# A change to a kernel

A Trainium2 kernel in raw Bass. Each change is traced through the code before it is run; then its result is given, and at the end why.

## The inputs

From the reference program:

~~~python
D_MODEL = 1024
BATCH = 1
SEQ = 256
DEPTH = 2
EPS = 1e-6
ROPE_THETA = 10000.0
D_FF = 2816
GDN_HEADS = 4
GDN_DK = 128
GDN_DV = 128
GDN_CONV = 4
GDN_CHUNK = 64
RET_HEADS = 4
RET_DK = 64
RET_DV = 128
RET_CHUNK = 64
DIL_HEADS = 4
DIL_DH = 128
DIL_PATTERNS = ((128, 1), (512, 4), (2048, 16))
DIFF_HEADS = 4
DIFF_DK = 64
DIFF_DV = 128
Q_BLOCK = 128
GDN_QK_W = GDN_HEADS * GDN_DK
GDN_V_W = GDN_HEADS * GDN_DV
GDN_CONV_W = 2 * GDN_QK_W + GDN_V_W
RET_QK_W = RET_HEADS * RET_DK
RET_V_W = RET_HEADS * RET_DV
IN0_SPLITS = (GDN_CONV_W, GDN_V_W, GDN_HEADS, GDN_HEADS, RET_QK_W, RET_QK_W, RET_V_W, RET_V_W)
IN0_W = sum(IN0_SPLITS)
MIX0_W = GDN_V_W + RET_V_W
DIL_W = DIL_HEADS * DIL_DH
DIFF_QK_W = DIFF_HEADS * 2 * DIFF_DK
DIFF_V_W = DIFF_HEADS * DIFF_DV
IN1_SPLITS = (DIL_W, DIL_W, DIL_W, DIFF_QK_W, DIFF_QK_W, DIFF_V_W)
IN1_W = sum(IN1_SPLITS)
MIX1_W = DIL_W + DIFF_V_W
N_EVEN = (DEPTH + 1) // 2
N_ODD = DEPTH // 2
MIX_WIDTH = 1024
A_GROUPS = 4
CHUNK = 128
def setup_inputs(seed=0):
    out = dict(first_inputs(seed))
    for name, value in second_inputs(seed + 1).items():
        if name != "x":
            out[name + "_2"] = value
    return out
def setup_inputs(seed=0):
    import zlib
    import numpy as np
    out = dict(_drawn_inputs(seed))
    spreads = {}
    factors = {'l1_lambda_k1': 8.271,
     'l1_lambda_k2': 7.46,
     'sgu_ln_b_2': 3.824,
     'rwkv_w2_2': 3.825,
     'nsa_cmp_pos_k_2': 8.0,
     'moe_router_b_2': 4.307,
     'l0_ffn2_norm': 2.779,
     'l1_ffn2_norm': 2.936,
     'rwkv_k_k_2': 2.763,
     'rwkv_gn_b_2': 3.156,
     'nsa_cmp_pos_v_2': 2.91,
     'l1_ffn1_norm': 4.294,
     'l1_mix_norm': 3.362,
     'l1_diff_norm': 3.317}
    for name, (base, spread) in spreads.items():
        noise = np.random.default_rng([zlib.crc32(name.encode()), seed]).standard_normal(out[name].shape)
        drawn = base * np.exp(spread * noise) if base else spread * noise
        out[name] = jnp.asarray(drawn.astype(out[name].dtype))
    for name, factor in factors.items():
        out[name] = (out[name] * factor).astype(out[name].dtype)
    return out
~~~

## The kernel

This version passes the check below. Parts that the changes do not touch are left out, as marked.

~~~python
import math
from contextlib import ExitStack
import numpy as np
import concourse.bass as bass
from concourse import mybir
F32 = mybir.dt.float32
F32R = mybir.dt.float32r
BF16 = mybir.dt.bfloat16
ACT = mybir.ActivationFunctionType
ALU = mybir.AluOpType
AX = mybir.AxisListType
P = 128
SEQ, D_MODEL, D_FF = 256, 1024, 2816
TT = SEQ // P
KT = D_MODEL // P
EXPERTS, D_EXPERT = 8, 1408
EPS = 1e-6
STEP = 3 * D_MODEL
COLS = STEP // KT
# ... lines 20 to 26 left out
NETWORK = [("ffn", 0), ("delta", 1), ("ffn", 2), ("ffn", 3), ("attention", 4), ("ffn", 5), ("final", 0),
           ("rwkv", 6), ("ffn", 7), ("sparse", 8), ("moe", 9), ("final", 1)]
FF_STEPS, EXPERT_STEPS = D_FF // P, D_EXPERT // P
OUT_STEPS = -(-D_MODEL // COLS)
# ... lines 31 to 34 left out
STEPS = {"ffn": FF_STEPS, "moe": EXPERTS * EXPERT_STEPS + 1, "final": 0, "delta": DELTA_T + DELTA_K + OUT_STEPS,
# ... lines 36 to 39 left out
        self.at, self.width = {}, 0
# ... lines 41 to 56 left out
class Progress:
    def __init__(self, marks, sem, name):
        self.marks, self.sem, self.name, self.n = marks, sem, name, 0
    def __call__(self, label=None):
# ... lines 61 to 66 left out
class Stage:
    def __init__(self, marks, sems, name):
        self.tensor, self.vector, self.scalar, self.pool = (
            sems.setdefault(f"{name}_{e}", Progress(marks, None, f"{name}_{e}"))
            for e in ("tensor", "vector", "scalar", "pool"))
STAGES = ("norm", "ffn", "delta", "attention", "rwkv", "sparse", "moe", "proj", "inverse")
def network_kernel(nc, x_in, stream, columns_in, rows_in, tables_in, gains_in, out, marks):
    ctx = ExitStack()
    with ctx:
        def sb(name, shape):
            return ctx.enter_context(nc.sbuf_tensor(name, shape, F32))
        def sem(name):
            return ctx.enter_context(nc.semaphore(name))
        ring = sb("ring", [P, SLOTS, STEP])
        X = sb("X", [P, TT, D_MODEL])
        hT_hi, hT_lo = (ctx.enter_context(nc.sbuf_tensor(n, [P, KT, SEQ], F32R)) for n in ("hT_hi", "hT_lo"))
        O = sb("O", [P, TT, D_MODEL])
# ... lines 84 to 87 left out
        rms = sb("rms", [P, TT])
        rstd = sb("rstd", [P, TT])
# ... lines 90 to 96 stand in the diff
                self.own, self.taken = ExitStack(), 0
                return self
            def __exit__(self, *error):
                self.own.close()
            def __call__(self, name, shape, dtype=F32):
                self.taken += 4 * math.prod(shape[1:])
                return self.own.enter_context(nc.sbuf_tensor(name, shape, dtype))
            def beyond_split(self, name):
                left = 4 * 4 * STEP - self.taken
                if left > 0:
                    self(name, [P, left // 4])
        with Arena() as take:
            w_hi, w_lo = (take(n, [P, 2, STEP], F32R) for n in ("w_hi", "w_lo"))
            silu, gated = (take(n, [P, 2, SEQ]) for n in ("silu", "gated"))
            act_hi, act_lo = (take(n, [P, 2, SEQ], F32R) for n in ("act_hi", "act_lo"))
            gain_row = take("gain_row", [P, D_MODEL])
            fT_hi, fT_lo = (take(n, [P, KT, SEQ], F32R) for n in ("fT_hi", "fT_lo"))
        def col(name):
            return columns[:, COLUMN[name]]
        def row(name):
            return rows[:, ROW[name]]
        def table(name):
            return tables[:, TABLE[name]]
        def wide(ap, n):
            return ap.unsqueeze(len(ap.shape)).to_broadcast(list(ap.shape) + [n])
        def over(ap, n):
            return ap.unsqueeze(1).to_broadcast([ap.shape[0], n, ap.shape[1]])
        ident, ones = table("ident"), table("ones")
        eps, ln_eps, gn_eps, two_eps = (table("eps")[:, i:i + 1] for i in range(4))
# ... lines 126 to 128 left out
        hi_last_ready = sem("hi_last_ready")
        lo_ready = sem("lo_ready")
        lo_last_ready = sem("lo_last_ready")
# ... lines 132 to 135 left out
        ffn_silu_ready = sem("ffn_silu_ready")
        ffn_gated = sem("ffn_gated")
        row_loaded = sem("gain_row_loaded")
        ffn_act_ready = sem("ffn_act_ready")
        stored = sem("out_stored")
        progress = {}
# ... lines 142 to 144 left out
        for name, one in progress.items():
            one.sem = sem(name)
        first_loaded, loaded = progress["first_loaded"].sem, progress["loaded"].sem
        norm, ffn, delta, attn = (stages[n] for n in ("norm", "ffn", "delta", "attention"))
        rwkv, sparse, moe, proj, inverse = (stages[n] for n in ("rwkv", "sparse", "moe", "proj", "inverse"))
        def after(label):
            name, n = marks.get(label, ("norm_tensor", 1))
            return progress[name].sem, n
        bank_of, bank_order = {}, []
        def open_bank(pe, label):
            n = len(bank_order)
            bank_of[label] = n % 8
            bank_order.append(label)
            if n >= 8 and bank_order[n - 8] is not None:
                pe.wait_ge(*after(f"used {bank_order[n - 8]}"))
            return psum[:, n % 8, :]
# ... lines 161 to 169 left out
        def bank(label):
            return psum[:, bank_of[label], :]
        first_step, total = [], 0
        for kind, _ in NETWORK:
            first_step.append(total)
            total += STEPS[kind]
        moe_first = total - sum(STEPS[kind] for kind, _ in NETWORK if kind == "moe")
# ... lines 177 to 180 left out
        def split_hi(act, g, gv, parts=range(3), freed=None):
# ... lines 182 to 191 left out
        def split_lo(dve, g, gv, parts=range(2)):
            k = in_ring(g, g)[0]
            for i in parts:
                dve.wait_ge(hi_ready, 2 * gv + i + 1)
                dve.tensor_tensor(part(w_lo, g, i), ring[:, k, i * PART:(i + 1) * PART], part(w_hi, g, i).bitcast(F32), ALU.subtract) \
                   .then_inc(lo_ready, 1)
        def split_lo_last(pool, g, gv):
            k = in_ring(g, g)[0]
            pool.wait_ge(hi_last_ready, gv + 1)
            pool.tensor_tensor(part(w_lo, g, 2), ring[:, k, 2 * PART:STEP], part(w_hi, g, 2).bitcast(F32), ALU.subtract) \
                .then_inc(lo_last_ready, 1)
# ... lines 203 to 205 left out
        def three_passes(pe, out_, w, x, first, last):
            pe.matmul(out_, w[0], x[0], start=first, stop=False, skip_group_check=True)
            pe.matmul(out_, w[0], x[1], start=False, stop=False, skip_group_check=True)
            return pe.matmul(out_, w[1], x[0], start=False, stop=last, skip_group_check=True)
        idle_w = ident.bitcast(BF16)[:, 0:P]
        idle_x = ident.bitcast(BF16).unsqueeze(1).to_broadcast([P, 2, 2 * P])
        def keep_warm(pe, bank_, n):
            for _ in range(n):
                pe.matmul(bank_.rearrange("p (o c) -> p o c", o=2), idle_w, idle_x, start=True, stop=True, skip_group_check=True)
# ... lines 215 to 228 left out
        def gain_of(n):
            return columns[:, KT * NETWORK[n][1]:KT * (NETWORK[n][1] + 1)]
# ... lines 231 to 245 left out
        def norm_turned_scalar(act, n):
            for t, q in places(KT, range(TT)):
                act.wait_ge(*after(f"norm {n} turn {t} {q}"))
                src = bank(f"norm {n} turn {t} {q}")
                for k in range(4):
                    act.activation(hT_hi[normed(t, q, k)], src[:, k * P:(k + 1) * P], ACT.Copy, scale=gain_of(n)[:, q + k:q + k + 1]) \
                       .then_inc(*norm.scalar(f"norm {n} hi {t} {q}"))
        def norm_tensor(pe, n):
            turn_tensor(pe, f"norm {n}", norm, KT, [f"norm {n} xn {t}" for t in range(TT)], warm=(4, 0))
# ... lines 255 to 314 left out
        def turn_tensor(pe, name, stage, tiles, sources, ts=range(TT), warm=(0, 0)):
# ... lines 316 to 328 left out
        def turn_vector(dve, name, stage, tiles, ts=range(TT)):
# ... lines 330 to 335 left out
        def turn_scalar(act, name, stage, tiles, ts=range(TT)):
# ... lines 337 to 339 left out
        def wait_hT(eng, name, t=TT - 1, k=KT - 1):
            eng.wait_ge(*after(f"{name} hT {t} {k - k % 4}"))
# ... lines 342 to 355 left out
        def proj_tensor(pe, name, g0, kinds, source, tiles=KT, between={}, after_first=None, warm=0, after_tile={}, keep_last=False):
# ... lines 357 to 391 left out
        def proj_copies_scalar(act, name, at, kinds, place, between={}, ahead=False):
            g0 = first_step[at]
            act.wait_ge(*after(f"norm {at} rstd"))
            for n, (s, kind, j) in enumerate(proj_tiles(kinds)):
# ... lines 396 to 399 left out
                if owner(n, kind) == 0:
                    act.wait_ge(*after(f"{name} {s} {j}"))
                    (dst, src), = place(s, j, bank(f"{name} {s} {j}"))
                    act.activation(dst, src, ACT.Copy, scale=rstd[:, j:j + 1]).then_inc(*proj.scalar(f"used {name} {s} {j}"))
        def proj_copies_vector(dve, name, at, kinds, place, between={}, ahead=False):
# ... lines 405 to 429 left out
        def wait_proj(eng, name, kinds, steps=range(99)):
            tiles = [(owner(n, kind), s, j) for n, (s, kind, j) in enumerate(proj_tiles(kinds)) if s in steps]
            for mine in range(2):
                for _, s, j in [x for x in tiles if x[0] == mine][-1:]:
                    eng.wait_ge(*after(f"used {name} {s} {j}"))
        def out_tensor(pe, name, at, tiles=KT, after_first=None, warm=0):
            g0, into_ffn = first_step[at] + STEPS[NETWORK[at][0]] - OUT_STEPS, NETWORK[at + 1][0] == "ffn"
# ... lines 437 to 454 stand in the diff
                head_scalar(act, at + 1, (0,))
                split_hi(act, g0 + OUT_STEPS, g0 + OUT_STEPS, freed=f"{name} out {OUT_STEPS - 2} {TT - 1}")
                head_scalar(act, at + 1, (1, 2))
# ... lines 458 to 467 stand in the diff
                c0, c1 = s * COLS, min((s + 1) * COLS, D_MODEL)
                dve.wait_ge(*after(f"{name} out {s} {j}"))
                dve.tensor_tensor(X[:, j, c0:c1], X[:, j, c0:c1], bank(f"{name} out {s} {j}")[:, 0:c1 - c0], ALU.add) \
                   .then_inc(*proj.vector(f"used {name} out {s} {j}"))
# ... lines 472 to 477 stand in the diff
                    head_vector(dve, at + 1, (1, 2))
            if into_ffn:
# ... lines 480 to 482 left out
        def out_turn_vector(dve, name, at, stage, tiles=KT, meanwhile=None):
# ... lines 484 to 495 left out
        for kind, _ in NETWORK:
# ... lines 497 to 613 left out
        def load_gain_row(act, which):
            act.dma_start(gain_row[:, :], gains_in[which].partition_broadcast(P)).then_inc(row_loaded, 16)
        def gained(dve, at, to):
            dve.wait_ge(row_loaded, 16 * sum(kind in ("final", "moe") for kind, _ in NETWORK[:at + 1]))
            for t in range(TT):
                yield dve.scalar_tensor_tensor(to[:, t, :], X[:, t, :], rstd[:, t:t + 1], gain_row[:, :], ALU.mult, ALU.mult)
        def final_vector(dve, at):
            for t in range(TT):
                rstd_vector(dve, at, t)
            for t, ins in enumerate(gained(dve, at, X)):
                ins.then_inc(*norm.vector(f"x {at + 1} {t}"))
                for k in range(KT):
                    marks[f"x {at + 1} {t} {k}"] = marks[f"x {at + 1} {t}"]
# ... lines 627 to 662 left out
        def inverse_tensor(pe, name, T, U, Y, AM, warm=0):
# ... lines 664 to 836 left out
            def does(label, *args, **kw):
                act.activation(*args, **kw).then_inc(*delta.scalar(label))
# ... lines 839 to 888 left out
            def root(t, label):
                mine = slice(8 * t, 8 * t + 8)
                act.wait_ge(*after(label))
                act.wait_ge(*after(f"used delta ro {t}"))
                does(f"delta o square {t}", d_out_square[:, t, :], O[:, t, :], ACT.Square)
                act.wait_ge(*after(f"delta o sum {t}"))
                does(f"delta o root {t}", d_rms[:, mine], d_sum[:, mine], ACT.Sqrt, scale=1.0 / P, bias=eps)
# ... lines 896 to 902 left out
            def does(label, op, *args, wait=None):
                op(*args).then_inc(*delta.vector(label))
            def settle():
                dve.wait_ge(*delta.vector.so_far())
# ... lines 907 to 1033 left out
        def softmax_tail_vector(dve, stage, name, S, small, count=None):
# ... lines 1035 to 1050 left out
        def turn_unit_tensor(pe, stage, label, s, source, warm=0):
# ... lines 1052 to 1111 left out
            def does(label, *args, **kw):
                act.activation(*args, **kw).then_inc(*attn.scalar(label))
# ... lines 1114 to 1139 left out
            def does(label, op, *args):
                op(*args).then_inc(*attn.vector(label))
            def settle():
                dve.wait_ge(*attn.vector.so_far())
# ... lines 1144 to 1333 left out
            def does(label, *args, **kw):
                act.activation(*args, **kw).then_inc(*sparse.scalar(label))
# ... lines 1336 to 1379 left out
            def does(label, op, *args):
                op(*args).then_inc(*sparse.vector(label))
            def settle():
                dve.wait_ge(*sparse.vector.so_far())
# ... lines 1384 to 1499 left out
        def matrices(ap, first=0):
# ... lines 1501 to 1628 left out
            def does(label, *args, **kw):
                act.activation(*args, **kw).then_inc(*rwkv.scalar(label))
# ... lines 1631 to 1675 left out
            def root(t):
                act.wait_ge(*after(f"rwkv y var {t}"))
                does(f"rwkv y root {t}", r_stat[:, 4, 8 * t:8 * t + 8], r_stat[:, 3, 8 * t:8 * t + 8], ACT.Sqrt, scale=1.0 / 64, bias=gn_eps)
# ... lines 1679 to 1694 left out
            def does(label, op, *args):
                op(*args).then_inc(*rwkv.vector(label))
            def settle():
                dve.wait_ge(*rwkv.vector.so_far())
# ... lines 1699 to 1842 left out
        UP_BANK, AUX_BANK, DOWN_LAG = 4, 6, 2
        CHUNKS = [(t, h) for t in range(TT) for h in range(2)]
        with Arena() as take:
            take.beyond_split("m_filler")
            take("m_kept", [P, 8 * SEQ + D_MODEL])
            hn_hi, hn_lo = (take(n, [P, TT, D_MODEL], F32R) for n in ("hn_hi", "hn_lo"))
# ... lines 1849 to 1863 stand in the diff
        even_taken = sem("moe_even_taken")
        odd_taken = sem("moe_odd_taken")
# ... lines 1866 to 1887 left out
        def unit(m):
            e, s = divmod(m, EXPERT_STEPS)
            first = m - s % 2
# ... lines 1891 to 1893 left out
        def up_products(u, n, tiles, o):
            banks = psum[:, UP_BANK:UP_BANK + 2, :] if tiles == 2 else psum[:, UP_BANK + u % 2:UP_BANK + u % 2 + 1, :]
            return banks[:, :, o * n * P:(o + 1) * n * P]
        def by_tile(x, u, n, tiles):
            return x[:, :, 0:n * P] if tiles == 2 else x[:, u % 2:u % 2 + 1, 0:n * P]
        def turned_unit(u, fs, tiles):
            slots = tiles * P
            b = up_bank(u, 0, tiles).rearrange("p (f c) -> p f c", f=2)
# ... lines 1902 to 1933 stand in the diff
            def piece(x, p, first=False):
                if p == 0:
                    pe.wait_ge(pick_ready, 3 * x + 3)
                if p >= 2 or not first:
                    pe.wait_ge(odd_taken if p % 2 else even_taken, half * x + p // 2)
                b, what = psum[:, AUX_BANK + p % 2, :], pieces(tiles)[p]
                if what == "back":
                    for j in range(tiles):
                        for t in range(TT):
                            ins = pe.transpose(b[:, (j * TT + t) * P:(j * TT + t + 1) * P], m_pick[:, t, j * P:(j + 1) * P].bitcast(F32), ident)
# ... lines 1944 to 1950 stand in the diff
                    for k in range(512 // slots):
# ... lines 1952 to 1955 left out
                ins.then_inc(piece_ready, 1)
# ... lines 1957 to 1967 left out
            def up(m, after_quarter=None):
# ... lines 1969 to 1972 left out
                if s == 0:
                    pe.wait_ge(even_taken, half * e + half)
                    pe.wait_ge(odd_taken, half * e + half)
# ... lines 1976 to 1987 left out
            def turn(m):
                u, fs = unit(m)
                pe.wait_ge(ffn_gated, 2 * (f0 + u) + 1)
# ... lines 1991 to 1995 left out
            def down(f, g, part_):
# ... lines 1997 to 2000 left out
                for j in range(tiles):
                    for h in range(2):
                        c = slice(part_ * PART + h * 512, part_ * PART + (h + 1) * 512)
# ... lines 2004 to 2009 stand in the diff
                fs = unit(m)[1]
                up(m, (lambda: turn(m - 1)) if tiles == 1 and m == fs[0] and m > 0 else None)
                if m < DOWN_LAG:
                    pe.nop().then_inc(steps_used, 1)
                else:
                    pe.wait_ge(lo_last_ready, moe_first + m + 1)
                    down(m - DOWN_LAG, moe_first + m, 2)
                pe.wait_ge(ffn_up_ready, f0 + m + 1)
                pe.nop().then_inc(early_used, 1)
# ... lines 2019 to 2029 left out
            if tiles == 1:
                turn(MOE_STEPS - 1)
            down(MOE_STEPS - 1, total - 1, 1)
# ... lines 2033 to 2049 stand in the diff
            def piece(x, parity, p):
                act.wait_ge(piece_ready, n_pieces * x + p + 1)
# ... lines 2052 to 2060 left out
            def round_act(m):
                u, fs = unit(m)
                act.wait_ge(turned_ready, u + 1)
                act.wait_ge(steps_used, moe_first + m + 1)
                act.activation(act_of(act_hi, fs, tiles), turned_unit(u, fs, tiles), ACT.Copy).then_inc(ffn_gated, 1)
            def result(e, parity):
                act.wait_ge(steps_used, moe_first + EXPERT_STEPS * (e + 1) + DOWN_LAG)
# ... lines 2068 to 2083 stand in the diff
                    if what == "result":
                        result(x, x % 2)
# ... lines 2086 to 2096 left out
        def moe_vector(dve, at):
            def does(label, op, *args):
# ... lines 2099 to 2119 stand in the diff
                does(None, dve.tensor_tensor, m_above[:, t, :, :], over(l, EXPERTS), wide(l, EXPERTS), ALU.is_gt)
                does(None, dve.tensor_tensor, m_equal[:, t, :, :], over(l, EXPERTS), wide(l, EXPERTS), ALU.is_equal)
# ... lines 2122 to 2133 left out
            dve.wait_ge(*after("moe exp"))
# ... lines 2135 to 2139 left out
            settle()
            does(None, dve.tensor_tensor, m_route[:, 0:EXPERTS, 1, :].rearrange("p e t -> p t e"), m_logits[:, :, :],
# ... lines 2142 to 2147 stand in the diff
                 m_rank[:, :, :], ALU.add, ALU.mult)
            does("used moe before", dve.tensor_reduce, m_most[:, :], b[:, TT * EXPERTS:(TT + 1) * EXPERTS], AX.X, ALU.max)
            settle()
# ... lines 2151 to 2175 stand in the diff
                ins.then_inc(odd_taken, 1)
            def result(e, parity):
                for j in range(tiles):
# ... lines 2179 to 2185 stand in the diff
                dve.wait_ge(ffn_gated, 2 * (f0 + u) + 2)
                dve.tensor_tensor(act_of(act_lo, fs, tiles), turned_unit(u, fs, tiles), act_of(act_hi, fs, tiles).bitcast(F32), ALU.subtract) \
                   .then_inc(ffn_act_ready, 1)
            def chunk(e, c):
                t, h = CHUNKS[c]
# ... lines 2191 to 2206 stand in the diff
                    if what == "result":
                        result(x, x % 2)
                        rounded(m)
                if g + 2 < total:
                    split_lo(dve, g + 2, g + 2, (0,))
                if tiles == 1 and m == fs[-1] and not result_in(m, tiles):
# ... lines 2213 to 2219 stand in the diff
                        piece(x, x % 2, p)
                if tiles == 2 and m == fs[-1] and not result_in(m, tiles):
# ... lines 2222 to 2227 left out
            dve.wait_ge(chunk_added, len(CHUNKS) * EXPERTS)
# ... lines 2229 to 2240 left out
        def _(pe):
            pe.wait_ge(first_loaded, 16 * FIRST_LOADS)
            for at, (kind, n) in enumerate(NETWORK):
# ... lines 2244 to 2248 left out
                    head_tensor(pe, at)
                elif NETWORK[at - 1][0] == "final":
# ... lines 2251 to 2258 stand in the diff
                else:
                    MIXERS[kind]["tensor"](pe, at)
        @block.scalar
        def _(act):
            act.wait_ge(first_loaded, 16 * FIRST_LOADS)
# ... lines 2264 to 2280 stand in the diff
                elif kind != "final":
                    MIXERS[kind]["scalar"](act, at)
        @block.vector
        def _(dve):
            dve.wait_ge(first_loaded, 16 * FIRST_LOADS)
            for at, (kind, n) in enumerate(NETWORK):
# ... lines 2287 to 2293 stand in the diff
                    if at == 0:
                        split_lo(dve, 0, 0)
# ... lines 2296 to 2302 stand in the diff
                if kind == "ffn":
# ... lines 2304 to 2307 left out
        def _(pool):
# ... lines 2309 to 2317 left out
        def _(sp):
            sp.dma_start(X[:, :, :], x_in.rearrange("o (t p) d -> p (o t) d", p=P)).then_inc(first_loaded, 16)
# ... lines 2320 to 2322 left out
            def load_early(g, gv, before):
                k = in_ring(g, g)[0]
                if before is not None:
                    sp.wait_ge(lo_ready, 2 * (before + 1))
                sp.dma_start(ring[:, k, 0:2 * PART], stream[gv, :, 0:2 * PART]).then_inc(early_loaded[k], 16)
            def load_late(g, gv, before):
                k = in_ring(g, g)[0]
                if before is not None:
                    sp.wait_ge(lo_last_ready, before + 1)
# ... lines 2332 to 2350 left out
            for t in range(TT):
                sp.wait_ge(*after(f"x {len(NETWORK)} {t}"))
                sp.dma_start(out.rearrange("o (t p) d -> p (o t) d", p=P)[:, t, :], X[:, t, :]).then_inc(stored, 16)
# ... lines 2354 to 2364 left out
def expert_steps(gate, up, down):
    steps = np.zeros((EXPERTS * EXPERT_STEPS + 1, P, STEP), np.float32)
    for e in range(EXPERTS):
        for s in range(0, EXPERT_STEPS, 2):
            c = slice(s * P, min(s + 2, EXPERT_STEPS) * P)
            both = np.concatenate([by_row_tile(gate[e][:, c]), by_row_tile(up[e][:, c])], axis=2)
# ... lines 2371 to 2380 left out
    at = 0
# ... lines 2382 to 2388 left out
    for kind, n in NETWORK:
# ... lines 2390 to 2437 left out
    c[:, COLUMN["router"]] = by_row_tile(a["moe_router_2"][0]).reshape(P, -1)
# ... lines 2439 to 2471 left out
    for half, theta, dim in ((32, 10000.0, 64), (64, 10000.0, 128), (8, 500000.0, 16)):
# ... lines 2473 to 2496 left out
    marks = {}
    for _ in range(2):
# ... lines 2499 to 2504 left out
~~~

## The check

Each version is built for the chip and then run in the instruction-level simulator with its race detector on. The run must end, and the outputs must be finite and agree with the reference within bounds. A version can fail by a data race, a semaphore race, a deadlock, NaN or inf, wrong values, a read of memory that it has not written, or a refusal by the build. The simulator fills memory that was never written with NaN and refuses most reads of bytes that still belong to an earlier tile. The race detector takes semaphore waits and drains, with what follows from them, as order. Queue order serves between TensorE's matmuls and transposes, except in the row-tile case below; on another engine it does not order a compute instruction's write after an earlier compute instruction's read, whatever the distance. It also counts as data races, when nothing orders them, two engines on one PSUM bank and 32-partition quadrant, reads included; two matmuls from different row tiles of one tiling mode into one bank and quadrant; and two Pool instructions in which different Q7 cores both read or both write the same 16 partitions, the cores being counted from each operand's start partition. A wait on an engine's compute instruction covers its earlier compute instructions. Most reads of SBUF or PSUM bytes last written under another tensor's name are refused, padding included.

## Change 1, to the kernel above

~~~diff
--- before.py
+++ after.py
@@ -90,7 +90,7 @@
         rstd_f = sb("rstd_f", [P, TT])
         rstd_diag = O[:, 0, 0:TT * P].rearrange("p (t c) -> p t c", t=TT)
         rstd_row = sb("rstd_row", [P, SEQ])
-        warm = sb("warm", [P, 1])
+        warm, warm_exp, warm_silu = (sb(n, [P, 1]) for n in ("warm", "warm_exp", "warm_silu"))
         psum = ctx.enter_context(nc.psum_tensor("psum", [P, 8, 512], F32))
         class Arena:
             def __enter__(self):
@@ -437,18 +437,25 @@
             if into_ffn:
                 skip_banks(0 if after_first is None else 6)
             heads = {(1, 0): lambda: head_tensor(pe, at + 1, (0,)), (2, 0): lambda: head_tensor(pe, at + 1, (1, 2))}
+            routes = {(1, 0): lambda: route_turn_tensor(pe, at + 1, 0), (1, 1): lambda: router_tensor(pe, range(0, 2), True),
+                      (2, 0): lambda: [route_turn_tensor(pe, at + 1, p) for p in (1, 2)]}
             proj_tensor(pe, f"{name} out", g0, "k" * OUT_STEPS, name, tiles, after_first=after_first, warm=warm,
-                        after_tile=heads if into_ffn else {}, keep_last=into_ffn)
+                        after_tile=heads if into_ffn else routes, keep_last=into_ffn)
         def out_scalar(act, at, name, done, stage, tiles=KT, meanwhile=None):
             g0 = first_step[at] + STEPS[NETWORK[at][0]] - OUT_STEPS
             if meanwhile is None:
                 turn_scalar(act, name, stage, tiles, range(TT - 1))
             act.wait_ge(*after(done))
+            if NETWORK[at + 1][0] == "moe":
+                load_gain_row(act, 2)
             split_hi(act, g0, g0)
             if meanwhile is not None:
                 turn_scalar(act, name, stage, tiles, range(TT - 1))
                 meanwhile()
             turn_scalar(act, name, stage, tiles, range(TT - 1, TT))
+            if NETWORK[at + 1][0] == "moe":
+                route_scalar(act, at + 1)
+                return
             for g in range(g0 + 1, g0 + OUT_STEPS):
                 split_hi(act, g, g)
             if NETWORK[at + 1][0] == "ffn":
@@ -458,10 +465,16 @@
                 split_hi(act, g0 + OUT_STEPS + 1, g0 + OUT_STEPS + 1, (0, 1), freed=f"{name} out {OUT_STEPS - 1} {TT - 1}")
         def out_pool(pool, at):
             g0 = first_step[at] + STEPS[NETWORK[at][0]] - OUT_STEPS
-            for g in range(g0, min(g0 + OUT_STEPS + 1, moe_first)):
+            if NETWORK[at + 1][0] == "moe":
+                route_pool(pool, at + 1)
+                return
+            for g in range(g0, g0 + OUT_STEPS + 1):
                 split_lo_last(pool, g, g)
         def out_vector(dve, name, at):
             g0, into_ffn = first_step[at] + STEPS[NETWORK[at][0]] - OUT_STEPS, NETWORK[at + 1][0] == "ffn"
+            into_moe = NETWORK[at + 1][0] == "moe"
+            if into_moe:
+                router_vector(dve, at + 1)
             for s, kind, j in proj_tiles("k" * OUT_STEPS):
                 if j == 0 and g0 + s + 1 < moe_first:
                     split_lo(dve, g0 + s + 1, g0 + s + 1)
@@ -472,6 +485,11 @@
                 for k in range(KT):
                     if c0 < (k + 1) * P <= c1:
                         marks[f"x {at + 1} {j} {k}"] = marks[f"used {name} out {s} {j}"]
+                if into_moe and (s, j) == (2, 0):
+                    dve.wait_ge(*after(f"moe square 1 {TT - 1}"))
+                    dve.scalar_tensor_tensor(m_partial[:, :], m_squares[:, 0, :], eps, m_squares[:, 1, :], ALU.add, ALU.add) \
+                       .then_inc(*moe.vector("moe partial"))
+                    split_lo(dve, moe_first, moe_first, (0,))
                 if into_ffn and (s, j) == (1, 1):
                     head_vector(dve, at + 1, (0,))
                 elif into_ffn and (s, j) == (2, 0):
@@ -1849,15 +1867,110 @@
             y_hi, y_lo = (take(n, [P, TT, D_MODEL], F32R) for n in ("y_hi", "y_lo"))
             m_pick = take("m_pick", [P, TT, SEQ], F32R)
             m_back = take("m_back", [P, 2, TT, SEQ], F32R)
-            m_now = take("m_now", [P, 2, TT])
-            m_gate = take("m_gate", [P, 2, TT])
+            m_now = take("m_now", [P, 3, TT])
+            m_gate = take("m_gate", [P, 2, TT, 2])
             m_route = take("m_route", [P, EXPERTS + 1, 2, TT])
             m_logits, m_rank = (take(n, [P, TT, EXPERTS]) for n in ("m_logits", "m_rank"))
             m_above, m_equal = (take(n, [P, TT, EXPERTS, EXPERTS]) for n in ("m_above", "m_equal"))
             m_one = take("m_one", [P, 2, TT])
             m_most = take("m_most", [P, 1])
             m_most_int = take("m_most_int", [P, 1], mybir.dt.int32)
-            m_router_hi, m_router_lo = (take(n, [P, KT, EXPERTS], F32R) for n in ("m_router_hi", "m_router_lo"))
+            m_router = take("m_router", [P, KT, EXPERTS])
+            m_squares = take("m_squares", [P, OUT_STEPS, TT])
+            m_partial = take("m_partial", [P, TT])
+        with Arena() as take:
+            take.beyond_split("x_filler")
+            take("x_kept", [P, 8 * SEQ + D_MODEL])
+            take("x_rows", [P, 2 * TT * D_MODEL])
+            m_xT = take("m_xT", [P, KT, SEQ])
+            m_squared = take("m_squared", [P, TT, D_MODEL])
+        def out_piece(s):
+            return slice(s * COLS, min((s + 1) * COLS, D_MODEL))
+        def route_turn_tensor(pe, n, p, ts=range(TT)):
+            b = open_bank(pe, f"moe turn {p}" if len(ts) == TT else f"moe turn {p} at {ts[0]}")
+            for t in ts:
+                for i in range(2):
+                    k = 2 * p + i
+                    pe.wait_ge(*after(f"x {n} {t} {k}"))
+                    ins = pe.transpose(b[:, (i * TT + t) * P:(i * TT + t + 1) * P], X[:, t, k * P:(k + 1) * P], ident)
+                ins.then_inc(*moe.tensor(f"moe turn {p} {t}"))
+        def router_tensor(pe, ks, first=False):
+            b = open_bank(pe, "moe logits") if first else bank("moe logits")
+            for k in ks:
+                for t in range(TT):
+                    pe.wait_ge(*after(f"moe xT {k // 2} {t}"))
+                    ins = pe.matmul(b[:, EXPERTS * t:EXPERTS * (t + 1)], m_xT[:, k, t * P:(t + 1) * P], m_router[:, k, :],
+                                    start=k == 0 and t == 0, stop=k == KT - 1, skip_group_check=True)
+                    if k == KT - 1:
+                        ins.then_inc(*moe.tensor(f"moe logits {t}"))
+        def route_copy_scalar(act, p, ts=range(TT)):
+            act.wait_ge(*after(f"moe turn {p} {ts[-1]}"))
+            src = bank(f"moe turn {p}" if len(ts) == TT else f"moe turn {p} at {ts[0]}").rearrange("p (i c) -> p i c", i=2)
+            c = slice(ts[0] * P, (ts[-1] + 1) * P)
+            act.activation(m_xT[:, 2 * p:2 * p + 2, c], src[:, :, c], ACT.Copy).then_inc(*moe.scalar(f"used moe turn {p}"))
+            for t in ts:
+                marks[f"moe xT {p} {t}"] = marks[f"used moe turn {p}"]
+        def route_scalar(act, n):
+            g0 = moe_first - OUT_STEPS
+            def square(s, t):
+                c = out_piece(s)
+                act.wait_ge(*after(f"x {n} {t} {c.stop // P - 1}"))
+                act.activation(m_squared[:, t, c], X[:, t, c], ACT.Square, scale=D_MODEL ** -0.5,
+                               accum_out=m_squares[:, s, t:t + 1]).then_inc(*moe.scalar(f"moe square {s} {t}"))
+            def rounded(s, t):
+                act.wait_ge(*after(f"moe xg {s} {t}"))
+                act.activation(hn_hi[:, t, out_piece(s)], O[:, t, out_piece(s)], ACT.Copy).then_inc(*moe.scalar(f"moe hn hi {s} {t}"))
+            def root(t):
+                act.wait_ge(*after(f"moe square 2 {t}"))
+                act.wait_ge(*after("moe partial"))
+                act.activation(rms[:, t:t + 1], m_squares[:, 2, t:t + 1], ACT.Sqrt, bias=m_partial[:, t:t + 1]) \
+                   .then_inc(*moe.scalar(f"moe root {t}"))
+            act.activation(warm[:, :], eps, ACT.Sqrt)
+            split_hi(act, g0 + 1, g0 + 1)
+            for t in range(TT):
+                square(0, t)
+                rounded(0, t)
+            split_hi(act, g0 + 2, g0 + 2)
+            route_copy_scalar(act, 0)
+            for t in range(TT):
+                square(1, t)
+                rounded(1, t)
+            split_hi(act, moe_first, moe_first, (0,))
+            route_copy_scalar(act, 1)
+            split_hi(act, moe_first, moe_first, (1,))
+            route_copy_scalar(act, 2)
+            square(2, 0)
+            root(0)
+            rounded(2, 0)
+            route_copy_scalar(act, 3, (0,))
+            square(2, 1)
+            root(1)
+            rounded(2, 1)
+        def route_pool(pool, n):
+            g0 = moe_first - OUT_STEPS
+            def scaled(s, t):
+                c = out_piece(s)
+                pool.wait_ge(*after(f"x {n} {t} {c.stop // P - 1}"))
+                pool.tensor_tensor(O[:, t, c], X[:, t, c], gain_row[:, c], ALU.mult).then_inc(*moe.pool(f"moe xg {s} {t}"))
+            def less_rounded(s, t):
+                c = out_piece(s)
+                pool.wait_ge(*after(f"moe hn hi {s} {t}"))
+                pool.tensor_tensor(hn_lo[:, t, c], O[:, t, c], hn_hi[:, t, c].bitcast(F32), ALU.subtract).then_inc(*moe.pool(f"moe hn {s} {t}"))
+            split_lo_last(pool, g0, g0)
+            split_lo_last(pool, g0 + 1, g0 + 1)
+            pool.wait_ge(row_loaded, 16 * sum(kind in ("final", "moe") for kind, _ in NETWORK[:n + 1]))
+            for t in range(TT):
+                scaled(0, t)
+            split_lo_last(pool, g0 + 2, g0 + 2)
+            for t in range(TT):
+                less_rounded(0, t)
+            for s in (1, 2):
+                for t in range(TT):
+                    scaled(s, t)
+                    less_rounded(s, t)
+        def router_vector(dve, n):
+            dve.tensor_tensor(m_router[:, :, :], col("router").rearrange("p (k e) -> p k e", k=KT), wide(gain_of(n), EXPERTS), ALU.mult) \
+               .then_inc(*moe.vector("moe router"))
         turned_ready = sem("moe_turned_ready")
         pick_ready = sem("moe_pick_ready")
         piece_ready = sem("moe_piece_ready")
@@ -1902,32 +2015,33 @@
             return b[:, :, 0:slots] if len(fs) == 2 else b[:, fs[0] % 2:fs[0] % 2 + 1, 0:slots]
         def act_of(x, fs, tiles):
             return x[:, :, 0:tiles * P] if len(fs) == 2 else x[:, fs[0] % 2:fs[0] % 2 + 1, 0:tiles * P]
-        def by_load(eng, at, run):
+        def by_load(eng, at, run, final):
             eng.wait_ge(*after("moe most"))
             most = eng.value_load(m_most_int[0:1, 0:1], min_val=0, max_val=SEQ)
-            with eng.If(most > 1):
+            before = {name: one.n for name, one in progress.items()}
+            with eng.If(most < P + 1):
+                run(eng, at, 1)
+                final(eng, at + 1)
+            for name, n in before.items():
+                progress[name].n = n
+            with eng.Else():
                 run(eng, at, 2)
-            with eng.Else():
-                run(eng, at, 1)
+                final(eng, at + 1)
         def moe_tensor(pe, at):
-            b = open_bank(pe, "moe logits")
-            keep_warm(pe, b, 12)
-            pe.wait_ge(*after("moe router"))
-            for t in range(TT):
-                for k in range(KT):
-                    ins = three_passes(pe, b[:, EXPERTS * t:EXPERTS * (t + 1)], [x[:, k, t * P:(t + 1) * P] for x in (hT_hi, hT_lo)],
-                                       [x[:, k, :] for x in (m_router_hi, m_router_lo)], k == 0, k == KT - 1)
-            ins.then_inc(*moe.tensor("moe logits"))
+            route_turn_tensor(pe, at, 3, (0,))
+            router_tensor(pe, (2, 3))
+            route_turn_tensor(pe, at, 3, (1,))
+            router_tensor(pe, (4, 5, 6, 7))
             b = open_bank(pe, "moe before")
-            keep_warm(pe, b, 7)
+            keep_warm(pe, b, 9)
             pe.wait_ge(*after("moe chosen"))
-            for c, (w0, w1) in enumerate((("upper", None), ("ones", "upper"), ("ones", "ones"))):
-                o = b[:, c * EXPERTS:(c + 1) * EXPERTS]
-                ins = pe.matmul(o, table(w0), m_rank[:, 0, :], start=True, stop=w1 is None, skip_group_check=True)
-                if w1:
-                    ins = pe.matmul(o, table(w1), m_rank[:, 1, :], start=False, stop=True, skip_group_check=True)
-            ins.then_inc(*moe.tensor("moe before"))
-            by_load(pe, at, experts_tensor)
+            both, first = m_rank.rearrange("p t e -> p (t e)"), over(m_rank[:, 0, :], 2)
+            pe.matmul(b[:, 0:2 * EXPERTS], table("upper"), both, start=True, stop=False, skip_group_check=True)
+            pe.matmul(b[:, EXPERTS:3 * EXPERTS].rearrange("p (o e) -> p o e", o=2), ones, first, start=False, stop=False, skip_group_check=True)
+            pe.matmul(b[:, 2 * EXPERTS:3 * EXPERTS], ones, m_rank[:, 1, :], start=False, stop=True, skip_group_check=True) \
+              .then_inc(*moe.tensor("moe before"))
+            keep_warm(pe, bank("moe turn 3 at 0"), 6)
+            by_load(pe, at, experts_tensor, lambda pe, n: None)
         def experts_tensor(pe, at, tiles):
             slots, n_pieces, half = tiles * P, len(pieces(tiles)), len(pieces(tiles)) // 2
             f0 = ffn_steps_before[at]
@@ -1944,7 +2058,7 @@
                 elif what == "gate":
                     for j in range(tiles):
                         for t in range(TT):
-                            ins = pe.matmul(b[:, j:j + 1], m_pick[:, t, j * P:(j + 1) * P].bitcast(F32), m_now[:, 1, t:t + 1],
+                            ins = pe.matmul(b[:, 2 * j:2 * j + 2], m_pick[:, t, j * P:(j + 1) * P].bitcast(F32), m_now[:, 1:3, t],
                                             start=t == 0, stop=t == TT - 1, skip_group_check=True)
                 else:
                     source = (hn_hi, hn_lo)[what[0]]
@@ -2004,6 +2118,9 @@
                         ins = three_passes(pe, psum[:, 2 * j + h, :], [x[:, f % 2, j * P:(j + 1) * P] for x in (act_hi, act_lo)],
                                            [x[:, g % 2, c] for x in (w_hi, w_lo)], s == 0, s == EXPERT_STEPS - 1)
                 ins.then_inc(steps_used, 1)
+            for s in range(OUT_STEPS):
+                for t in range(TT):
+                    pe.wait_ge(*after(f"moe hn {s} {t}"))
             for p in range(n_pieces):
                 piece(0, p, True)
             for m in range(MOE_STEPS):
@@ -2033,17 +2150,18 @@
             for c in range(len(CHUNKS)):
                 chunk(EXPERTS - 1, (EXPERTS - 1) % 2, c)
         def moe_scalar(act, at):
-            act.wait_ge(*after("moe normed"))
-            act.activation(hn_hi[:, :, :], O[:, :, :], ACT.Copy).then_inc(*moe.scalar("moe normed hi"))
-            split_hi(act, moe_first, moe_first, (0, 1))
-            split_hi(act, moe_first + 1, moe_first + 1, (0, 1))
             for g in range(moe_first, moe_first + DOWN_LAG):
                 k, n = in_ring(g, g)
                 act.wait_ge(late_loaded[k], 16 * n)
             act.nop().then_inc(hi_last_ready, DOWN_LAG)
+            act.activation(warm_exp[:, :], eps, ACT.Exp)
             act.wait_ge(*after("moe less max"))
             act.activation(m_logits[:, :, :], m_logits[:, :, :], ACT.Exp).then_inc(*moe.scalar("moe exp"))
-            by_load(act, at, experts_scalar)
+            act.activation(warm_silu[:, :], eps, ACT.Silu)
+            def final(act, n):
+                load_gain_row(act, NETWORK[n][1])
+                norm_scalar(act, n)
+            by_load(act, at, experts_scalar, final)
         def experts_scalar(act, at, tiles):
             slots, n_pieces, half = tiles * P, len(pieces(tiles)), len(pieces(tiles)) // 2
             f0 = ffn_steps_before[at]
@@ -2068,16 +2186,21 @@
                 act.wait_ge(odd_taken, half * e + 1)
                 for j in range(tiles):
                     for h in range(2):
-                        act.activation(y_hi[:, j, h * 512:(h + 1) * 512], psum[:, 2 * j + h, :], ACT.Copy, scale=m_gate[:, parity, j:j + 1]) \
+                        act.activation(y_hi[:, j, h * 512:(h + 1) * 512], psum[:, 2 * j + h, :], ACT.Copy, scale=m_gate[:, parity, j, 0:1]) \
                            .then_inc(y_hi_ready, 1)
             for p in range(0, n_pieces, 2):
                 piece(0, 0, p)
+            split_hi(act, moe_first + 1, moe_first + 1, (0, 1))
             for m in range(MOE_STEPS):
                 (u, fs), g = unit(m), moe_first + m
                 if m == fs[-1]:
                     act.wait_ge(ffn_up_ready, f0 + m + 1)
                     act.wait_ge(ffn_act_ready, f0 + u - (0 if tiles == 2 else 1))
-                    act.activation(by_tile(silu, u, len(fs), tiles), up_products(u, len(fs), tiles, 0), ACT.Silu).then_inc(ffn_silu_ready, 1)
+                    act.wait_ge(odd_taken, half * (m // EXPERT_STEPS) + 1)
+                    for j in range(tiles):
+                        ins = act.activation(by_tile(silu, u, len(fs), tiles)[:, j, :], up_products(u, len(fs), tiles, 0)[:, j, :], ACT.Silu,
+                                             scale=m_gate[:, m // EXPERT_STEPS % 2, j, 1:2])
+                    ins.then_inc(ffn_silu_ready, 1)
                 if g + 2 < total:
                     split_hi(act, g + 2, g + 2, (0,))
                 for x, what, p in jobs(m, tiles):
@@ -2099,21 +2222,17 @@
                 op(*args).then_inc(*moe.vector(label))
             def settle():
                 dve.wait_ge(*moe.vector.so_far())
-            router = col("router").rearrange("p (k e) -> p k e", k=KT)
-            does(None, dve.tensor_copy, m_router_hi[:, :, :], router)
-            settle()
-            does("moe router", dve.tensor_tensor, m_router_lo[:, :, :], router, m_router_hi[:, :, :].bitcast(F32), ALU.subtract)
-            for ins in gained(dve, at, O):
-                ins.then_inc(*moe.vector("moe normed"))
-            dve.wait_ge(*after("moe normed hi"))
-            does(None, dve.tensor_tensor, hn_lo[:, :, :], O[:, :, :], hn_hi[:, :, :].bitcast(F32), ALU.subtract)
-            for g in range(moe_first, moe_first + 2):
-                split_lo(dve, g, g)
-            dve.wait_ge(hi_last_ready, moe_first + DOWN_LAG)
-            dve.nop().then_inc(lo_last_ready, DOWN_LAG)
-            dve.wait_ge(*after("moe logits"))
-            does("used moe logits", dve.tensor_tensor, m_logits[:, :, :], bank("moe logits")[:, 0:TT * EXPERTS].rearrange("p (t e) -> p t e", t=TT),
-                 over(row("router_b"), TT), ALU.add)
+            dve.wait_ge(*after("moe turn 3 1"))
+            does("moe xT 3 1", dve.tensor_copy, m_xT[:, 6:8, P:2 * P], bank("moe turn 3 at 1").rearrange("p (i c) -> p i c", i=2)[:, :, P:2 * P])
+            split_lo(dve, moe_first, moe_first, (1,))
+            for t in range(TT):
+                dve.wait_ge(*after(f"moe root {t}"))
+            does(None, dve.reciprocal, rstd[:, :], rms[:, :])
+            settle()
+            dve.wait_ge(*after(f"moe logits {TT - 1}"))
+            for t in range(TT):
+                does("used moe logits", dve.scalar_tensor_tensor, m_logits[:, t, :], bank("moe logits")[:, EXPERTS * t:EXPERTS * (t + 1)],
+                     rstd[:, t:t + 1], row("router_b"), ALU.mult, ALU.add)
             settle()
             for t in range(TT):
                 l = m_logits[:, t, :]
@@ -2142,6 +2261,10 @@
                  wide(m_one[:, 1, :], EXPERTS), ALU.mult)
             does(None, dve.memset, m_route[:, EXPERTS, 0, :], -1.0)
             does(None, dve.memset, m_route[:, EXPERTS, 1, :], 0.0)
+            does("moe now", dve.tensor_copy, m_now[:, 2, :], rstd[:, :])
+            dve.wait_ge(lo_last_ready, moe_first)
+            dve.wait_ge(hi_last_ready, moe_first + DOWN_LAG)
+            dve.nop().then_inc(lo_last_ready, DOWN_LAG)
             dve.wait_ge(*after("moe before"))
             b = bank("moe before")
             does(None, dve.scalar_tensor_tensor, m_rank[:, :, :], b[:, 0:TT * EXPERTS].rearrange("p (t e) -> p t e", t=TT), 1.0,
@@ -2151,25 +2274,26 @@
             does(None, dve.tensor_scalar, m_route[:, 0:EXPERTS, 0, :].rearrange("p e t -> p t e"), m_rank[:, :, :], -1.0, None, ALU.add)
             does("moe most", dve.tensor_copy, m_most_int[:, :], m_most[:, :])
             settle()
-            by_load(dve, at, experts_vector)
-            for t in range(TT):
-                dve.nop().then_inc(*ffn.vector(f"x {at + 1} {t}"))
+            pick(dve, 0, SEQ)
+            def final(dve, n):
+                for t in range(TT):
+                    dve.nop().then_inc(*ffn.vector(f"x {n} {t}"))
+                final_vector(dve, n)
+            by_load(dve, at, experts_vector, final)
+        def pick(dve, x, slots):
+            dve.tensor_copy(m_now[:, 0:2, :], m_route[:, x, :, :]).then_inc(pick_ready, 1)
+            dve.wait_ge(pick_ready, 3 * x + 1)
+            for t in range(TT):
+                dve.tensor_scalar(m_pick[:, t, 0:slots], table("slots")[:, 0:slots], m_now[:, 0, t:t + 1], None, ALU.is_equal) \
+                   .then_inc(pick_ready, 1)
         def experts_vector(dve, at, tiles):
             slots, n_pieces = tiles * P, len(pieces(tiles))
             f0 = ffn_steps_before[at]
-            def pick(x, first=False):
-                if not first:
-                    dve.wait_ge(piece_ready, n_pieces * x)
-                dve.tensor_copy(m_now[:, :, :], m_route[:, x, :, :]).then_inc(pick_ready, 1)
-                dve.wait_ge(pick_ready, 3 * x + 1)
-                for t in range(TT):
-                    dve.tensor_scalar(m_pick[:, t, 0:slots], table("slots")[:, 0:slots], m_now[:, 0, t:t + 1], None, ALU.is_equal) \
-                       .then_inc(pick_ready, 1)
             def piece(x, parity, p):
                 dve.wait_ge(piece_ready, n_pieces * x + p + 1)
                 b, what = psum[:, AUX_BANK + 1, :], pieces(tiles)[p]
                 if what == "gate":
-                    ins = dve.tensor_copy(m_gate[:, parity, 0:tiles], b[:, 0:tiles])
+                    ins = dve.tensor_copy(m_gate[:, parity, 0:tiles, :], b[:, 0:2 * tiles].rearrange("p (j o) -> p j o", o=2))
                 else:
                     n = 512 // slots
                     ins = dve.tensor_copy(gathered(hT_lo, tiles, parity, slice(what[1], what[1] + n)), b.rearrange("p (k s) -> p k s", k=n))
@@ -2179,7 +2303,7 @@
                     for h in range(2):
                         dve.wait_ge(y_hi_ready, 2 * tiles * e + 2 * j + h + 1)
                         c = slice(h * 512, (h + 1) * 512)
-                        dve.scalar_tensor_tensor(y_lo[:, j, c], psum[:, 2 * j + h, :], m_gate[:, parity, j:j + 1], y_hi[:, j, c].bitcast(F32),
+                        dve.scalar_tensor_tensor(y_lo[:, j, c], psum[:, 2 * j + h, :], m_gate[:, parity, j, 0:1], y_hi[:, j, c].bitcast(F32),
                                                  ALU.mult, ALU.subtract).then_inc(y_ready, 1)
             def rounded(m):
                 u, fs = unit(m)
@@ -2191,16 +2315,18 @@
                 dve.wait_ge(chunk_ready, len(CHUNKS) * e + c + 1)
                 x = X[:, t, h * 512:(h + 1) * 512]
                 dve.tensor_tensor(x, x, psum[:, AUX_BANK + c % 2, :], ALU.add).then_inc(chunk_added, 1)
-            dve.wait_ge(lo_last_ready, moe_first + DOWN_LAG)
-            pick(0, True)
             for p in range(1, n_pieces, 2):
                 piece(0, 0, p)
+            split_lo(dve, moe_first + 1, moe_first + 1)
             for m in range(MOE_STEPS):
                 (u, fs), g = unit(m), moe_first + m
                 if m == fs[-1]:
                     dve.wait_ge(ffn_silu_ready, f0 + u + 1)
-                    dve.tensor_tensor(by_tile(gated, u, len(fs), tiles), by_tile(silu, u, len(fs), tiles), up_products(u, len(fs), tiles, 1),
-                                      ALU.mult).then_inc(ffn_gated, 1)
+                    for j in range(tiles):
+                        ins = dve.scalar_tensor_tensor(by_tile(gated, u, len(fs), tiles)[:, j, :], up_products(u, len(fs), tiles, 1)[:, j, :],
+                                                       m_gate[:, m // EXPERT_STEPS % 2, j, 1:2], by_tile(silu, u, len(fs), tiles)[:, j, :],
+                                                       ALU.mult, ALU.mult)
+                    ins.then_inc(ffn_gated, 1)
                 if moe_first + DOWN_LAG <= g + 1 < total - 1:
                     split_lo_last(dve, g + 1, g + 1)
                 for x, what, p in jobs(m, tiles):
@@ -2213,7 +2339,8 @@
                     rounded(m)
                 for x, what, p in jobs(m, tiles):
                     if what == "pick":
-                        pick(x)
+                        dve.wait_ge(piece_ready, n_pieces * x)
+                        pick(dve, x, slots)
                     elif what == "chunk":
                         chunk(x, p)
                     elif what == "piece" and p % 2:
@@ -2251,8 +2378,6 @@
                     keep_warm(pe, psum[:, 7, :], 16)
                     head_tensor(pe, at)
                 if kind == "moe":
-                    norm_tensor(pe, at)
-                    wait_hT(pe, f"norm {at}")
                     moe_tensor(pe, at)
                 elif kind == "ffn":
                     ffn_tensor(pe, at)
@@ -2264,17 +2389,17 @@
             for at, (kind, n) in enumerate(NETWORK):
                 if at == first_mixer:
                     act.wait_ge(loaded, 16 * LOADS)
-                if kind in ("final", "moe"):
-                    load_gain_row(act, n if kind == "final" else 2)
-                    norm_scalar(act, at)
-                else:
+                if kind == "final":
+                    if NETWORK[at - 1][0] != "moe":
+                        load_gain_row(act, n)
+                        norm_scalar(act, at)
+                elif kind != "moe":
                     head_scalar(act, at, (3,) if after_mixer(at) else PAIRS)
                     if at == 0:
                         split_hi(act, 0, 0)
                         split_hi(act, 1, 1, (0, 1))
                     stats_scalar(act, at)
                 if kind == "moe":
-                    norm_turned_scalar(act, at)
                     moe_scalar(act, at)
                 elif kind == "ffn":
                     ffn_scalar(act, at)
@@ -2287,7 +2412,8 @@
                 if at == first_mixer:
                     dve.wait_ge(loaded, 16 * LOADS)
                 if kind == "final":
-                    final_vector(dve, at)
+                    if NETWORK[at - 1][0] != "moe":
+                        final_vector(dve, at)
                     continue
                 if kind != "moe":
                     head_vector(dve, at, (3,) if after_mixer(at) else PAIRS)
@@ -2296,7 +2422,6 @@
                     if kind == "ffn" and not after_mixer(at):
                         split_lo(dve, first_step[at] + 1, first_step[at] + 1)
                 else:
-                    norm_vector(dve, at)
                     moe_vector(dve, at)
                 if kind == "moe":
                     continue
~~~

### Trace

1. Hunks in order.
- `warm_exp`, `warm_silu`: two new [P,1] tensors.
- `out_tensor`: `routes` hooks (turns 0 to 2, router k 0..1) before the moe stage.
- `out_scalar`: `load_gain_row(act, 2)` moved earlier; `route_scalar` then return.
- `out_pool`: `route_pool`.
- `out_vector`: `router_vector`; `m_partial` and `split_lo(moe_first, (0,))` at (s, j) = (2, 0).
- Arenas: `m_now` [P,3,TT], `m_gate` [P,2,TT,2], `m_router`, `m_squares`, `m_partial`; a second arena with `m_xT`, `m_squared`; new route functions.
- `by_load`: condition `most < P + 1`, `final` inside both arms, counters rewound.
- `moe_tensor`: turn 3, router k 2..7, three matmuls into "moe before", warm-up into "moe turn 3 at 0".
- Gate matmul two columns wide; waits on "moe hn s t".
- `moe_scalar`, `experts_scalar`: warm activations, scaled Silu, moved `split_hi`.
- `moe_vector`, `pick`, `experts_vector`: copy of turn 3 t=1, reciprocal, scaled logits, moved `lo_last_ready` nop, scaled gating.
- Engine blocks: moe norm removed.

2. Arena offsets, in floats from the common base. Both fillers take 4·STEP = 12288; `m_kept` and `x_kept` take 8·256+1024 = 3072, ending at 15360. The FFN arena holds w 12288, silu/gated 1024, act 1024, `gain_row` 1024, with `gain_row` also ending at 15360, and `fT_hi`, `fT_lo` after it. So `gain_row` lies under the kept padding and is untouched. `hn_hi`, `hn_lo` = 4096 match `x_rows` = 4096. `m_xT` (2048) aliases `y_hi` and `m_squared` (2048) aliases `y_lo`. Are `y_hi` and `y_lo` written after the last use? `result` waits on `steps_used` from TensorE, which follows the router reads in queue order. The `y_lo` writer on VectorE has waited for "moe root 1", which follows `square(2, 1)` on ScalarE. Both close.

3. Do `m_router`, `hn_*`, `m_xT` and `m_squares` overwrite live sparse buffers? These now get written during the sparse out projection. ScalarE has passed `after(done)`; `router_vector` has no wait of its own. The sparse arena's layout is left out, so this stays open.

4. `O` reuse. `scaled(0, 0)` on Pool writes `O[:, 0, 0:384]` after "x n 0 2", the VectorE add of out tile (0, 0). The turn of `O` into hT for t=1 reads `O[:, 1, :]`. `scaled(0, 1)` waits on out tile (0, 1), whose matmuls need hT of t=1, hence the transposes of `O`. The wait chain orders it.

5. Column labels. COLS = 384, so pieces are 0:384, 384:768, 768:1024, and `c.stop // P - 1` = 2, 5, 7. The mark rule `c0 < (k+1)*P <= c1` gives k 0..2 to s=0, 3..5 to s=1, 6..7 to s=2. Turn 0 (k 0, 1) runs after tile (1,0) and needs s=0. Turns 1 and 2 (k 2..5) run after (2,0) and need s=1 for both t, already issued. Turn 3 needs s=2. Each dependency points backwards on TensorE.

6. Cycle search at (2,0). VectorE waits "moe square 1 1". ScalarE reaches it after `split_hi(g0+2)`, `route_copy_scalar(0)`, and `rounded(0, t)` and `rounded(1, 0)`. `rounded(1, 0)` needs "moe xg 1 0". Pool reaches it after `split_lo_last(g0+2)` (needs `split_hi(g0+2)`, earlier on ScalarE) and `less_rounded(0, t)`. `router_tensor(range(0,2))` after (1,1) needs copy 0, which follows `split_hi(g0+2)`. That call's buffer-free wait (lines 182 to 191) is left out; step g0 ended before (1,0) in TensorE order, so a wait on it is met. `split_lo(moe_first, (0,))` needs `split_hi(moe_first, (0,))`, which reuses the buffer of g0+1, finished at (1,1). No cycle among the printed lines.

7. Router accumulation. Only k=0, t=0 has `start`. The Trainium skill, "PSUM — Partial Sum Buffer", states that a first matmul clears the written bits of the whole bank on the quadrants written, and later matmuls overwrite where the bit is clear. So k=0, t=1 overwrites columns 8:16, and k=1..7 add. Banks opened while logits is live: out (2,0), turn 1, turn 2, out (2,1), turn 3 at 0, turn 3 at 1, before. That is seven, so the rotation of eight does not return to it.

8. Is `m_router` ordered before the router matmuls, which lost `pe.wait_ge(*after("moe router"))`? They wait "moe xT 0 t", from copy 0, from turn 0, which waited on VectorE's add "x n t k". That add is later than `router_vector` on VectorE, and a wait covers earlier instructions. Covered.

9. Bank conflicts in turn 3. t=0 and t=1 use separate banks; ScalarE reads the first, VectorE the second. `keep_warm(pe, bank("moe turn 3 at 0"), 6)` writes after router k=6 waited "moe xT 3 0", the ScalarE copy. Router k=6, t=1 waits "moe xT 3 1", VectorE's label. VectorE reads logits only after "moe logits 1", the last matmul. Ordered. The label "used moe turn 3 at 0" is never set, but `open_bank` needs it only eight openings later, and the experts use fixed banks.

10. "moe before". Matmul 1 writes 0:16 with `upper`·rank for both t. Matmul 2 covers 8:24: it adds ones·rank0 on 8:16 and overwrites 16:24. Matmul 3 adds ones·rank1 on 16:24. That equals the old three groups. Matmul 1's `start` clears the bits set by the warm-up. One matmul thus spans set and clear columns, handled element by element on the chip by the same page.

11. `rms` and `rstd`. `rms` = sqrt(sq2 + (sq0 + eps + sq1)), with scale D^-0.5 squared giving the mean. `root` waits on its own square and on "moe partial". Logits = (X·(router·gain))·rstd + bias. Silu(rstd·gate)·(rstd·up) restores the norm per slot through `m_gate[..., 1]`. `m_now[:, 2, :]` is written once and settled before `pick_ready`.

12. Scale reads of `m_gate`. ScalarE waits `odd_taken >= half*e + 1`; old `result` used the same count for the gate piece. VectorE reads its own write after `ffn_silu_ready`, which follows that wait. The overwrite at expert e+2 depends on `jobs`, left out.

13. Neighbours on one engine. `act.activation(warm[:, :], eps, ACT.Sqrt)` has no increment; other writers of `warm` are left out, and the two new tensors avoid a repeated write in moe. On Pool, `less_rounded` reads `O` after "moe hn hi", which follows "moe xg". `lo_last_ready`: VectorE's nop now waits `lo_last_ready >= moe_first`, so Pool's increments land first. `split_hi(moe_first + 1)` in `experts_scalar` writes the buffer of g0+2 after pieces that TensorE issued past the out projection. `lo_ready` order stays (0), (1), then moe_first+1.

14. Branches. Counters are rewound before `Else`; both arms emit the same labelled increments, so the marks agree. `pick(dve, 0, SEQ)` gives 3 increments, matching `3*x + 3`. `row_loaded` counts: first final 16, moe 32, last final 48, which `gained` expects. The last load overwrites `gain_row` after ScalarE's `rounded(2, 1)` waited for Pool's last read. A Python loop sits between the `If` and `Else` blocks but emits nothing.

15. Weighing. No printed line gives a certain fault. Open points are the sparse arena aliasing (step 3) and unseen waits; a failure there would be a race or a stale read. The riskiest new access is the router matmul reading `m_router` and `m_xT`, closed by `pe.wait_ge(*after(f"moe xT {k // 2} {t}"))`. A pass is the forecast.

Verdict before the run: it passes the check (chance of passing: 62 in 100).

### Result

The version passed the check. It also gave the right result on a Trainium2 chip.

## Why change 1 passed

A near version failed with a data race:

~~~text
PsumBankConflict: PSUM bank conflict (core 0): Activation READ(psum) and the earlier PE WRITE(psum) both use PSUM bank 1, partitions 0-31, and nothing orders them: the earlier instruction is PE instruction #10841 and engine Activation is only synchronized with PE instructions through #10835.
Prior Instruction I-9050 :  PE Matmult wait:S[proj_vector]>=90 out=[dt.float32@psum_set+896:[[4096, 128], [1, 128]]] in=[dt.float32@tables_set+4:[[5166, 128], [1, 128]], dt.float32@X_set+1920:[[2048, 128], [1, 128]]] start_tensor_calc=True stop_tensor_calc=True is_transpose=True tile_size=(128, 128) tile_position=(0, 0)  update:S[moe_tensor]++1
[cut]
~~~

From that version to this one (the hunks that bear on the fault; 3 others are left out):

~~~diff
--- before.py
+++ after.py
@@ -1888,6 +1888,5 @@
             return slice(s * COLS, min((s + 1) * COLS, D_MODEL))
         def route_turn_tensor(pe, n, p, ts=range(TT)):
-            label = f"moe turn {p}"
-            b = bank(label) if label in bank_of and ts[0] > 0 else open_bank(pe, label)
+            b = open_bank(pe, f"moe turn {p}" if len(ts) == TT else f"moe turn {p} at {ts[0]}")
             for t in ts:
                 for i in range(2):
@@ -1907,5 +1906,5 @@
         def route_copy_scalar(act, p, ts=range(TT)):
             act.wait_ge(*after(f"moe turn {p} {ts[-1]}"))
-            src = bank(f"moe turn {p}").rearrange("p (i c) -> p i c", i=2)
+            src = bank(f"moe turn {p}" if len(ts) == TT else f"moe turn {p} at {ts[0]}").rearrange("p (i c) -> p i c", i=2)
             c = slice(ts[0] * P, (ts[-1] + 1) * P)
             act.activation(m_xT[:, 2 * p:2 * p + 2, c], src[:, :, c], ACT.Copy).then_inc(*moe.scalar(f"used moe turn {p}"))
@@ -2042,5 +2041,5 @@
             pe.matmul(b[:, 2 * EXPERTS:3 * EXPERTS], ones, m_rank[:, 1, :], start=False, stop=True, skip_group_check=True) \
               .then_inc(*moe.tensor("moe before"))
-            keep_warm(pe, bank("moe turn 3"), 6)
+            keep_warm(pe, bank("moe turn 3 at 0"), 6)
             by_load(pe, at, experts_tensor, lambda pe, n: None)
         def experts_tensor(pe, at, tiles):
@@ -2225,5 +2224,5 @@
                 dve.wait_ge(*moe.vector.so_far())
             dve.wait_ge(*after("moe turn 3 1"))
-            does("moe xT 3 1", dve.tensor_copy, m_xT[:, 6:8, P:2 * P], bank("moe turn 3").rearrange("p (i c) -> p i c", i=2)[:, :, P:2 * P])
+            does("moe xT 3 1", dve.tensor_copy, m_xT[:, 6:8, P:2 * P], bank("moe turn 3 at 1").rearrange("p (i c) -> p i c", i=2)[:, :, P:2 * P])
             split_lo(dve, moe_first, moe_first, (1,))
             for t in range(TT):
~~~

The most fragile place is turn 3, transposed in two halves, t=0 and t=1, with the t=0 half copied out by ScalarE in between. The check's stated rule decides it: two engines on one PSUM bank and 32-partition quadrant are a race unless a wait orders them. The Trainium skill, "PSUM — Partial Sum Buffer", agrees: disjoint columns of one bank and quadrant still collide.

In the near version, `bank(label) if label in bank_of and ts[0] > 0` put both halves in one bank. The message's PE instruction is a transpose reading `X_set+1920` = 1024 + 7·128, so `X[:, 1, k=7]`, into `psum_set+896` = 512 + 3·128, which is bank 1 and `(i * TT + t) * P` for i=1, t=1. The line of the ScalarE instruction is cut from the message. The distance 10841 - 10835 = 6 fits the four matmuls of `router_tensor(pe, (2, 3))` and the two t=1 transposes, so ScalarE was ordered up to the last t=0 transpose; that is `route_copy_scalar(act, 3, (0,))`, which waits only on "moe turn 3 0".

TensorE issues the t=1 half after `router_tensor(pe, (2, 3))`, which waits on "moe xT 1 t", never on "moe xT 3 0". The passing line `open_bank(pe, ... f"moe turn {p} at {ts[0]}")` gives each half its own bank, read by one engine each. The wait on "moe logits 1" before both of VectorE's logits reads keeps the logits bank from the same kind of conflict. Whether the separate `warm_exp` and `warm_silu` tensors are needed is not shown.

The trace in hindsight. Step 9 decided it: "t=0 and t=1 use separate banks; ScalarE reads the first, VectorE the second". That separation is what the near version lacked. 

Steps 3, 6, 12 and 13 rested on left-out lines (sparse arena layout, the wait inside `split_hi`, `jobs`, other writers of `warm`); step 12 also leaned on the old `result` count, and step 14's value 48 on how the arms' load executes. The run settles these for the arm the inputs took: no stale read, race or deadlock. The other arm of `by_load` is not shown as run.

To carry over. When a change splits a group of transposes into halves that are copied out of PSUM while TensorE goes on writing, check that each half gets its own bank, or that the later write waits on the earlier copy; different columns of one bank and quadrant are no protection.
